# A change to a kernel

A Trainium2 kernel in raw Bass. Each change is traced through the code before it is run; then its result is given, and at the end why.

## The inputs

From the reference program:

~~~python
D_MODEL = 1024
BATCH = 1
SEQ = 256
DEPTH = 2
D_MIX = D_MODEL
D_ATTN = D_MIX // 2
D_CONV = D_MIX - D_ATTN
N_HEADS = 4
QK_NOPE = 128
QK_ROPE = 64
V_HEAD = D_ATTN // N_HEADS
Q_LORA = 256
KV_LORA = 128
CONV_WIDTH = 3
D_IN = Q_LORA + KV_LORA + QK_ROPE + 3 * D_CONV
ROPE_BASE = 10000.0
Q_BLOCK = 128
D_FF = 2816
N_EXPERTS = 8
TOP_K = 2
D_FF_EXPERT = 3584
N_DENSE = (DEPTH + 1) // 2
N_MOE = DEPTH // 2
RMS_EPS = 1e-6
LN_EPS = 1e-5
DEEPNORM_ALPHA = (2 * DEPTH) ** 0.25
DEEPNORM_BETA = (8 * DEPTH) ** -0.25
ADA_INIT_SCALE = 0.1
kernel_name = "hybrid_mla_shortconv_moe_deepnorm_adaln"
_drawn_inputs = setup_inputs
def setup_inputs(seed: int = 0) -> dict:
    key = jax.random.key(seed)
    ks = iter(jax.random.split(key, 32))
    nrm = lambda shape, std: jax.random.normal(next(ks), shape, jnp.float32) * std
    gain = lambda shape: 1.0 + nrm(shape, 0.01)
    L = DEPTH
    x = nrm((BATCH, SEQ, D_MODEL), 1.0)
    c = nrm((BATCH, D_MODEL), 1.0)
    positions = (jnp.arange(SEQ, dtype=jnp.int32)[None, :]
                 + jax.random.randint(next(ks), (BATCH, 1), 0, 1024, dtype=jnp.int32))
    b_ada = nrm((L, 6, D_MODEL), 0.01)
    b_ada = b_ada.at[:, 2].add(1.0).at[:, 5].add(1.0).reshape(L, 6 * D_MODEL)
    return {
        "x": x,
        "c": c,
        "positions": positions,
        "w_in": nrm((L, D_MODEL, D_IN), D_MODEL ** -0.5),
        "q_norm_g": gain((L, Q_LORA)),
        "kv_norm_g": gain((L, KV_LORA)),
        "w_uq": nrm((L, Q_LORA, N_HEADS * (QK_NOPE + QK_ROPE)), Q_LORA ** -0.5),
        "w_ukv": nrm((L, KV_LORA, N_HEADS * (QK_NOPE + V_HEAD)), KV_LORA ** -0.5),
        "conv_w": nrm((L, CONV_WIDTH, D_CONV), CONV_WIDTH ** -0.5),
        "mix_norm_g": gain((L, D_MIX)),
        "w_o": nrm((L, D_MIX, D_MODEL), D_MIX ** -0.5 * DEEPNORM_BETA),
        "w_ada": nrm((L, D_MODEL, 6 * D_MODEL), D_MODEL ** -0.5 * ADA_INIT_SCALE),
        "b_ada": b_ada,
        "ln1_g": gain((L, D_MODEL)),
        "ln1_b": nrm((L, D_MODEL), 0.01),
        "ln2_g": gain((L, D_MODEL)),
        "ln2_b": nrm((L, D_MODEL), 0.01),
        "ffn_w_gate": nrm((N_DENSE, D_MODEL, D_FF), D_MODEL ** -0.5),
        "ffn_w_up": nrm((N_DENSE, D_MODEL, D_FF), D_MODEL ** -0.5),
        "ffn_w_down": nrm((N_DENSE, D_FF, D_MODEL), D_FF ** -0.5 * DEEPNORM_BETA),
        "moe_router_w": nrm((N_MOE, D_MODEL, N_EXPERTS), D_MODEL ** -0.5),
        "moe_router_b": nrm((N_MOE, N_EXPERTS), 0.01),
        "moe_w_gate": nrm((N_MOE, N_EXPERTS, D_MODEL, D_FF_EXPERT), D_MODEL ** -0.5),
        "moe_w_up": nrm((N_MOE, N_EXPERTS, D_MODEL, D_FF_EXPERT), D_MODEL ** -0.5),
        "moe_w_down": nrm((N_MOE, N_EXPERTS, D_FF_EXPERT, D_MODEL), D_FF_EXPERT ** -0.5 * DEEPNORM_BETA),
    }
def setup_inputs(seed=0):
    import zlib
    import numpy as np
    out = dict(_drawn_inputs(seed))
    spreads = {}
    factors = {'q_norm_g': 6.894,
     'kv_norm_g': 8.0,
     'mix_norm_g': 8.0,
     'ln1_g': 2.713,
     'ln2_g': 3.415,
     'moe_router_b': 31.567,
     'ln2_b': 2.863}
    for name, (base, spread) in spreads.items():
        noise = np.random.default_rng([zlib.crc32(name.encode()), seed]).standard_normal(out[name].shape)
        drawn = base * np.exp(spread * noise) if base else spread * noise
        out[name] = __import__('jax').numpy.asarray(drawn.astype(out[name].dtype))
    for name, factor in factors.items():
        out[name] = (out[name] * factor).astype(out[name].dtype)
    return out
~~~

## The kernel

This version passes the check below. Parts that the changes do not touch are left out, as marked.

~~~python
from contextlib import ExitStack
import numpy as np
import concourse.bass as bass
from concourse import mybir
F32 = mybir.dt.float32
F32R = mybir.dt.float32r
I32 = mybir.dt.int32
ALU = mybir.AluOpType
ACT = mybir.ActivationFunctionType
AX_X = mybir.AxisListType.X
P = 128
D = 1024
KC = D // P
T = 256
TT = T // P
L = 2
HEADS, NOPE, ROPE, VH = 4, 128, 64, 128
# ... lines 18 to 20 left out
D_CONV = 512
CC = D_CONV // P
FF = 2816
FF_STEPS = FF // 256
E = 8
FE = 3584
E_STEPS = FE // 512
# ... lines 28 to 30 left out
ALPHA = float((2 * L) ** 0.25)
# ... lines 32 to 35 left out
RING = 7
SLOT = 4096
RING_PAD = 224
HALF_PAD = 128
UNIT = 1024
SRING = 4
ERING = 6
# ... lines 43 to 45 left out
FF_UNITS = 6 * (FF_STEPS - 1) + 2
E_UNITS = 12 * E_STEPS
# ... lines 48 to 52 left out
PRM = L * sum(rows for _, rows in SMALL)
PRM_LOADS = len(SMALL)
VECS = 6
# ... lines 56 to 72 stand in the diff
        scale = 2.0 ** (bits - 1 - np.floor(np.log2(abs(rest))))
        part = float(np.floor(rest * scale) / scale)
        parts.append(part)
# ... lines 76 to 82 left out
def trunk(nc, a, out):
    with ExitStack() as ctx:
        def sb(name, shape, dt=F32, stack=ctx):
            return stack.enter_context(nc.sbuf_tensor(name, shape, dt))
# ... lines 87 to 90 left out
        ps = ctx.enter_context(nc.psum_tensor("ps", [P, 8, 512], F32))
        sb("ring_pad", [P, RING_PAD])
        ring = ExitStack()
        raw = [sb(f"raw{k}", [P, SLOT], stack=ring) for k in range(RING)]
# ... lines 95 to 97 left out
        x_sb = sb("x_sb", [P, TT, D], stack=x_both)
# ... lines 99 to 101 left out
        yv = sb("yv", [P, TT, D])
        h_t = sb("h_t", [P, KC, T])
        ln_g = sb("ln_g", [P, D])
        ln_b = sb("ln_b", [P, D])
        gate1 = sb("gate1", [P, D])
# ... lines 107 to 112 left out
        att_tmp = sb("att_tmp", [P, D], stack=front)
# ... lines 114 to 116 left out
        ident = sb("ident", [P, P])
        c_col = sb("c_col", [P, KC])
        ones = sb("ones", [P, P])
        causal = sb("causal", [P, P])
        before = sb("before", [P, P])
# ... lines 122 to 129 left out
        logit = sb("logit", [P, TT, E], stack=route)
# ... lines 131 to 134 left out
        chosen = sb("chosen", [P, TT, E], stack=route)
# ... lines 136 to 138 left out
        cnt = sb("cnt", [P, 3, 2 * E], stack=route)
# ... lines 140 to 159 left out
        eps = sb("eps", [P, 3])
# ... lines 161 to 167 left out
        gstd = sb("gstd", [P, 2, TT])
        grr = sb("grr", [P, 2, TT])
# ... lines 170 to 192 left out
        qr = sb("qr", [P, TT, HEADS, ROPE], stack=mix)
        qr_t = sb("qr_t", [P, 2, T], stack=mix)
        late = ExitStack()
        qn_t = sb("qn_t", [P, HEADS, T], stack=late)
        kn_t = sb("kn_t", [P, HEADS, T], stack=late)
# ... lines 198 to 202 left out
        cv = sb("cv", [P, CC, T], stack=late)
        late.close()
        hx_lo1 = sb("hx_lo1", [P, KC // 2, T], F32R, mix)
        cu = sb("cu", [P, CC, T + 2], stack=mix)
# ... lines 207 to 213 stand in the diff
        sq = h_t[:, 0:CC, :]
# ... lines 215 to 235 left out
        e_hi = [w_hi[:, k, :] for k in range(SRING)]
        e_hi += [hx_lo0[:, :, :].rearrange("p c t -> p (c t)"), e_hi5[:, :]]
        xg_hi, xg_lo, xg = h_hi[:, :, 0:P], h_lo[:, :, 0:P], h_t[:, :, 0:P]
        slot_full = [sem(f"slot_full{k}") for k in range(RING)]
# ... lines 240 to 243 left out
        unit_hi, unit_lo, unit_used = sem("unit_hi"), sem("unit_lo"), sem("unit_used")
# ... lines 245 to 247 left out
        dve_order, act_order = sem("dve_order"), sem("act_order")
        bank7_full, bank7_free = sem("bank7_full"), sem("bank7_free")
# ... lines 250 to 256 left out
        gb_ready, gc_ready, cu_ready = sem("gb_ready"), sem("gc_ready"), sem("cu_ready")
        ssq_ready, rms_ready, zn_ready = sem("ssq_ready"), sem("rms_ready"), sem("zn_ready")
        znt_mm, znt_ready = sem("znt_mm"), sem("znt_ready")
        qn_mm, kn_mm, qr_mm, v_mm = sem("qn_mm"), sem("kn_mm"), sem("qr_mm"), sem("v_mm")
        qn_ready, kn_ready, qr_ready, v_ready = (sem("qn_ready"), sem("kn_ready"), sem("qr_ready"),
                                                 sem("v_ready"))
        qrt_mm, qrt_ready = sem("qrt_mm"), sem("qrt_ready")
        score_mm, max_ready, exp_ready, prob_ready = (sem("score_mm"), sem("max_ready"), sem("exp_ready"),
                                                      sem("prob_ready"))
        pt_mm, pt_ready = sem("pt_mm"), sem("pt_ready")
        conv_ready, conv_sq, conv_scaled = sem("conv_ready"), sem("conv_sq"), sem("conv_scaled")
        gstd_ready, grr_ready = sem("gstd_ready"), sem("grr_ready")
        yc_mm, yc_ready = sem("yc_mm"), sem("yc_ready")
        attn_mm, attn_sq, attn_scaled, ya_mm = sem("attn_mm"), sem("attn_sq"), sem("attn_scaled"), sem("ya_mm")
# ... lines 271 to 276 left out
        place_mm, plan_ready = sem("place_mm"), sem("plan_ready")
# ... lines 278 to 304 left out
        for l in range(L):
# ... lines 306 to 315 left out
                                 (2 * 768, 2 * 768 + 1024, 1, a["w_ukv"][l].rearrange("(c p) n -> p c n", p=P))], (v_mm, l + 1))
# ... lines 317 to 323 stand in the diff
                for s in range(FF_STEPS + 1):
                    if s < FF_STEPS:
                        cols = slice(s * 256, (s + 1) * 256)
# ... lines 327 to 340 left out
        for n, (name, parts, _) in enumerate(loads):
# ... lines 342 to 349 left out
        def wait_load(eng, name):
            eng.wait_ge(slot_full[place_of[name]], full_at[name])
        def moe_slot(m):
            return (L0 + m) % RING
        def moe_full(i, m):
            k = moe_slot(m)
            nth = sum(1 for q in range(m) if moe_slot(q) == k) + 1
            return i * (16 * (E_LOADS // RING)) + (filled[k] + 16 * nth)
        e_loads = []
        for j in range(E_STEPS + 1):
            if j < E_STEPS:
                e_loads += [("g", j), ("u", j)]
# ... lines 362 to 368 stand in the diff
                return ht_ready, HT[v] + c + 1
# ... lines 370 to 376 left out
        def bank7(use):
            return BANK7.index(use)
        def prm_col(l, name, k=0, n=1):
            base = PRM_AT[name] + l * dict(SMALL)[name] + k
            return prm[:, base:base + n]
        block = ctx.enter_context(nc.Block())
        @block.sync
        def _(sp):
# ... lines 385 to 468 left out
        def _(act):
            count = [0]
            def link(ins):
                count[0] += 1
                ins.then_inc(act_order, 1)
                act.wait_ge(act_order, count[0])
# ... lines 475 to 483 left out
            def drain_ada(l, vec, part=0):
                use = bank7(("ada", l, vec, part))
                act.wait_ge(bank7_full, use + 1)
                if vec in GATES:
                    act.activation((gate1 if vec == 2 else gate2)[:, part * 512:(part + 1) * 512], ps[:, 7, :],
                                   ACT.Copy).then_inc(bank7_free, 1)
                elif (l, vec) in TURNED:
                    row = {0: 0, 1: 1, 3: 2}[vec]
                    for c in range(4):
                        block = ps[:, 7, c * P:(c + 1) * P]
                        e = act.activation(block, block, ACT.Copy, accum_out=modc[:, l, row, 4 * part + c:4 * part + c + 1])
                    e.then_inc(bank7_free, 1)
                else:
                    row = {0: 0, 1: 1, 3: 2, 4: 3}[vec]
                    one = vec in (1, 4)
                    act.activation(modc[:, l, row, :], ps[:, 7, 0:KC], ACT.Identity,
                                   bias=ones[:, 0:1] if one else eps[:, 2:3]).then_inc(bank7_free, 1)
                k = l * VECS + vec
                if part == ada_parts(l, vec) - 1 and k + 2 < L * VECS:
                    ada_init(k + 2)
# ... lines 504 to 543 left out
            def mixer(l):
# ... lines 545 to 552 left out
                def unit(n):
                    name, at, g = mix_weight(l, n)
                    if at == 0:
                        wait_load(act, name)
                    if n >= MRING:
                        act.wait_ge(mix_used, g - MRING + 1)
                    act.activation(w_mix[:, n % MRING, :], slot_of(name)[:, at:at + UNIT], ACT.Copy).then_inc(mix_hi, 1)
# ... lines 560 to 590 left out
                act.activation(gc_t[:, :, :].rearrange("p c t -> p (c t)"), ps[:, 2:4, :].rearrange("p b n -> p (b n)"),
                               ACT.Copy).then_inc(gc_ready, 1)
# ... lines 593 to 598 left out
                act.activation(kr_t[:, :, :].rearrange("p a t -> p (a t)"), ps[:, 6, :], ACT.Copy).then_inc(znt_ready, 1)
                unit(11)
                ln_rows(2 * l)
                if l == 0:
                    drain_ada(0, 2, 0)
                else:
                    drain_ada(1, 4)
                act.wait_ge(qn_mm, l + 1)
                act.activation(qn_t[:, :, :].rearrange("p c t -> p (c t)"), ps[:, 2:4, :].rearrange("p b n -> p (b n)"),
# ... lines 608 to 622 stand in the diff
                    for h in range(HEADS):
# ... lines 624 to 654 stand in the diff
                    act.wait_ge(ff0_mm, 1)
                else:
                    act.wait_ge(unit_used, ff_first_unit(s) + 4)
                    act.wait_ge(hid_done, s)
                act.activation(sil[:, :], ps[:, 0, :], ACT.Silu).then_inc(silu_done, 1)
            def ff_hid(s):
                act.wait_ge(hid_done, s + 1)
                if s >= 1:
                    act.wait_ge(unit_used, ff_first_unit(s + 1))
                act.activation(hid_hi[:, :].rearrange("p (f n) -> p f n", f=4), hid, ACT.Copy).then_inc(hid_hi_ready, 1)
            def ff_unit(name, lo, u):
                if lo == 0:
                    wait_load(act, name)
                if u >= ERING:
                    act.wait_ge(unit_used, u - ERING + 1)
                act.activation(f_hi[u % ERING], slot_of(name)[:, lo:lo + UNIT], ACT.Copy).then_inc(unit_hi, 1)
# ... lines 671 to 685 left out
            for s in range(FF_STEPS + 1):
# ... lines 687 to 703 left out
                    ff_silu(s)
# ... lines 705 to 718 stand in the diff
            layer_std(2, 1)
            modulate(3, 1, 2, None, 1)
            for t in range(TT):
                act.wait_ge(xn_ready, TT * 2 + t + 1)
                act.dma_start(xn_rows[t * P:(t + 1) * P, :], yv[:, t, :]).then_inc(rows_stored, 16)
            act.wait_ge(rel_ready, 1)
            act.activation(expo[:, :, :], expo[:, :, :], ACT.Exp).then_inc(expo_ready, 1)
            def gathered(i):
                act.wait_ge(xg_mm, i + 1)
                for c in range(KC // 2):
                    e = act.activation(xg[:, c, :], ps[:, 5, c * P:(c + 1) * P], ACT.Identity,
                                       scale=modf[:, 3, 1, c:c + 1], bias=modf[:, 3, 0, c:c + 1])
                e.then_inc(xg_ready, 1)
                act.wait_ge(xg_ready, i + 1)
                act.activation(xg_hi[:, 0:KC // 2, :], xg[:, 0:KC // 2, :], ACT.Copy).then_inc(xg_hi_ready, 1)
# ... lines 734 to 736 left out
            def turned(i, part):
                act.wait_ge(xg_mm, i + 1)
                for c in range(4 * part, 4 * part + 4):
                    e = act.activation(xg[:, c, :], ps[:, 5 + c // 4, (c % 4) * P:(c % 4 + 1) * P], ACT.Identity,
                                       scale=modf[:, 3, 1, c:c + 1], bias=modf[:, 3, 0, c:c + 1])
# ... lines 742 to 823 left out
        def _(dve):
            count = [0]
            def link(ins):
                count[0] += 1
                ins.then_inc(dve_order, 1)
                dve.wait_ge(dve_order, count[0])
            def ada_part(l, n, first, last):
                k, name, kh = ADA_ORDER.index(("ada", l, n)), ("ada", l, n), n % 2
                w = slot_of(name).rearrange("p (c n) -> p c n", c=4)
                acc = ada_acc[:, (k // 2) % 2, :]
                for c in range(first, last):
                    if c == 0:
                        if k < EARLY:
                            dve.wait_ge(half_full[k], 16)
                        else:
                            wait_load(dve, name)
                        if kh == 0:
                            dve.wait_ge(ada_set, k // 2 + 1)
                        else:
                            dve.wait_ge(ada_summed, k)
                    if c == 2 and k < EARLY:
                        wait_load(dve, name)
                    if c == 3 and k in PE_ROWS:
                        continue
                    ins = dve.scalar_tensor_tensor(acc, w[:, c, :], c_act[:, 4 * kh + c:4 * kh + c + 1], acc, ALU.mult, ALU.add)
                    if c < (2 if k in PE_ROWS else 3):
                        link(ins)
                    else:
                        ins.then_inc(ada_summed, 1)
            def ada(l, n):
                ada_part(l, n, 0, 4)
# ... lines 855 to 927 left out
            def mixer(l, behind):
# ... lines 929 to 931 left out
                def unit(n):
                    name, at, g = mix_weight(l, n)
                    dve.wait_ge(mix_hi, g + 1)
                    dve.tensor_tensor(low_of(name)[:, at:at + UNIT], slot_of(name)[:, at:at + UNIT],
                                      w_mix[:, n % MRING, :].bitcast(F32), ALU.subtract).then_inc(mix_lo, 1)
# ... lines 937 to 943 left out
                unit(0)
# ... lines 945 to 950 stand in the diff
                    dve.tensor_scalar(zn[:, t, 0:Q_LORA], ps[:, 4 + t, 0:Q_LORA], rrms[:, 0, t:t + 1], None, ALU.mult)
# ... lines 952 to 956 left out
                link(dve.memset(kr[:, :, :, :, :], 0.0))
# ... lines 958 to 976 stand in the diff
                    cos = trig[:, 0, t:t + 1, :].to_broadcast([P, HEADS, HALF])
                    sin = trig[:, 1, t:t + 1, :].to_broadcast([P, HEADS, HALF])
# ... lines 979 to 1000 stand in the diff
                dve.wait_ge(conv_ready, l + 1)
# ... lines 1002 to 1022 stand in the diff
                    p = p0 if t == 0 else p1
# ... lines 1024 to 1056 stand in the diff
            def ff_unit(name, lo, u):
                dve.wait_ge(unit_hi, u + 1)
                dve.tensor_tensor(low_of(name)[:, lo:lo + UNIT], slot_of(name)[:, lo:lo + UNIT],
                                  f_hi[u % ERING].bitcast(F32), ALU.subtract).then_inc(unit_lo, 1)
# ... lines 1061 to 1100 left out
            def gated_ff(t, half, cols):
                if t == 1 and half == 1:
                    dve.wait_ge(unit_used, FF_UNITS)
# ... lines 1104 to 1114 left out
            def moe_lo(i, k):
                m = k // 4
                dve.wait_ge(unit_hi, i * E_UNITS + (FF_UNITS + k + 1))
# ... lines 1118 to 1126 stand in the diff
            dve.memset(place[:, :, ITEMS:], -1.0)
            dve.memset(share[:, :, ITEMS:], 0.0)
            dve.tensor_copy(e_no[:, :], slot_no[:, 0:E])
# ... lines 1130 to 1136 stand in the diff
            for t in range(TT):
                dve.tensor_scalar(expo[:, t, :], logit[:, t, :], top[:, t, 0:1], None, ALU.subtract).then_inc(rel_ready, 1) \
                    if t == TT - 1 else dve.tensor_scalar(expo[:, t, :], logit[:, t, :], top[:, t, 0:1], None, ALU.subtract)
# ... lines 1140 to 1153 left out
            dve.tensor_tensor(chosen[:, :, :], chosen[:, :, :], above[:, :, :], ALU.add).then_inc(chosen_ready, 1)
# ... lines 1155 to 1158 left out
            link(dve.reciprocal(exinv[:, :], exsum[:, :]))
            for t in range(TT):
# ... lines 1161 to 1174 stand in the diff
            for r in range(OVER):
                ins = dve.scalar_tensor_tensor(pick[:, r, :], rank[:, :], float(r), cnt[:, 0, E:], ALU.is_equal, ALU.mult)
# ... lines 1177 to 1379 left out
        def _(pe):
# ... lines 1381 to 1414 left out
            def warm(n, bank, l):
                pe.wait_ge(bank7_free, bank7(("ada", l, 2, 0)) + 1)
                for _ in range(n):
                    pe.matmul(ps[:, bank, :], ident[:, :], gate1[:, 0:512], start=True, stop=True)
# ... lines 1419 to 1446 left out
            def mixer(l):
# ... lines 1448 to 1510 left out
                for h in range(HEADS):
# ... lines 1512 to 1529 stand in the diff
                for t in range(TT):
                    keys = P * (t + 1)
                    for h in range(HEADS):
# ... lines 1533 to 1537 left out
                pe.wait_ge(conv_sq, l + 1)
                use_bank7(("ssq_conv", l))
                for t in range(TT):
                    for c in range(CC):
                        m = pe.matmul(ps[:, 7, t:t + 1], sq[:, c, t * P:(t + 1) * P], ones[:, 0:1],
                                      start=(c == 0), stop=(c == CC - 1))
                m.then_inc(bank7_full, 1)
                pe.wait_ge(conv_scaled, l + 1)
# ... lines 1546 to 1580 stand in the diff
                    for c in range(HEADS):
# ... lines 1582 to 1598 stand in the diff
                for f in range(2):
# ... lines 1600 to 1604 left out
            def ff_rows(s, what, bank):
                for k in range(2):
# ... lines 1607 to 1611 left out
                    for f in range(2):
                        for c in range(4):
                            cc, cols = 4 * k + c, slice(f * P, (f + 1) * P)
# ... lines 1615 to 1618 left out
            def ff_down(s):
                pe.wait_ge(hid_lo_ready, s + 1)
                last = s == FF_STEPS - 1
                def part(f, t, half):
# ... lines 1623 to 1670 left out
                    ff_down(s - 1)
# ... lines 1672 to 1680 stand in the diff
                    pe.matmul(o, h_t[:, c, t * P:(t + 1) * P], router_w[:, c, :], start=(c == 0), stop=False)
                m = pe.matmul(o, ones[0:1, :], router_b[:, :], start=False, stop=True)
# ... lines 1683 to 1693 stand in the diff
                    for t in range(TT):
                        m = pe.matmul(ps[:, 5 + c // 4, (c % 4) * P:(c % 4 + 1) * P], yv[:, t, c * P:(c + 1) * P],
# ... lines 1696 to 1707 left out
            pe.wait_ge(bank7_free, len(BANK7))
# ... lines 1709 to 1723 left out
                def unit(k):
                    pe.wait_ge(unit_lo, units + (FF_UNITS + k + 1))
                    at = (k % 4) * UNIT
                    return e_hi[k % ERING], low[moe_slot(k // 4)][:, at:at + UNIT]
# ... lines 1728 to 1825 left out
~~~

## The check

Each version is built for the chip and then run in the instruction-level simulator with its race detector on. The run must end, and the outputs must be finite and agree with the reference within bounds. A version can fail by a data race, a semaphore race, a deadlock, NaN or inf, wrong values, a read of memory that it has not written, or a refusal by the build. The simulator fills memory that was never written with NaN and refuses most reads of bytes that still belong to an earlier tile.

## Change 1, to the kernel above

~~~diff
--- before.py
+++ after.py
@@ -56,17 +56,18 @@
 GATES = (2, 5)
 BANK7 = [("ada", 0, 0, 0), "params", ("ada", 0, 1, 0)]
 PE_ROWS = (1, 2, 3)
-BANK7 += [("ada", 0, 2, 0), ("ada", 0, 2, 1), ("ada", 0, 3, 0), ("ssq_conv", 0), ("ada", 0, 4, 0), ("ssq_attn", 0)]
+BANK7 += [("ada", 0, 2, 0), ("ada", 0, 2, 1), ("ada", 0, 3, 0), ("ssq_conv", 0), ("ssq_attn", 0), ("ada", 0, 4, 0)]
 BANK7 += [("ada", 0, 5, 0), ("ada", 0, 5, 1), ("ada", 1, 0, 0), ("ada", 1, 0, 1), ("ada", 1, 1, 0), ("ada", 1, 1, 1)]
 BANK7 += [("ada", 1, 2, 0), ("ada", 1, 2, 1), ("ada", 1, 3, 0), ("ada", 1, 3, 1), ("ada", 1, 4, 0)]
 TURNED = ((1, 0), (1, 1), (1, 3))
-BANK7 += [("ssq_conv", 1), ("ada", 1, 5, 0), ("ada", 1, 5, 1), ("ssq_attn", 1)]
+BANK7 += [("ssq_conv", 1), ("ssq_attn", 1), ("ada", 1, 5, 0), ("ada", 1, 5, 1)]
 ADA_ORDER = [("ada", l, n) for l in range(L) for n in range(2 * VECS)]
 FF_ADA = [("ada", 0, 10), ("ada", 0, 11)] + [("ada", 1, n) for n in range(FF_STEPS - 2)]
 EARLY = 4
 MIX_UNITS = 12
 MRING = 3
 MIX_ADA = (((5, 6), (7,), (8, 9)), ((), (9, 10), (11,)))
+MIX_FIRST, MIX_LATE = ((4, 5, 6, 7), (9,)), ((8, 9), (10, 11))
 def split2pi():
     parts, rest = [], TWO_PI
     for bits in (8, 9, 9):
@@ -207,7 +208,7 @@
         mix.close()
         hx_hi, hx_lo = (hx_hi0, hx_hi1), (hx_lo0, hx_lo1)
         rp_k = cu[:, 0, 2:].rearrange("p (k t r) -> p k t r", k=4, t=TT)
-        rp_q = cv[:, :, :].rearrange("p k (t h r) -> p k t h r", t=TT, h=HEADS)
+        rp_q = h_t[:, 4:8, :].rearrange("p k (t h r) -> p k t h r", t=TT, h=HEADS)
         p0 = zn[:, :, :].rearrange("p t n -> p (t n)")[:, 0:HEADS * P].rearrange("p (h s) -> p h s", h=HEADS)
         p1, cv_t, a_t = gb_t, gc_t, cv
         p_t0, p_t1 = qn_t, kn_t[:, :, 0:P]
@@ -317,7 +318,7 @@
             for n in MIX_ADA[l][2]:
                 load_ada(l, n)
             load_pe(("oc", l), [(0, SLOT, 4, a["w_o"][l][512:1024, :].rearrange("(c p) n -> p c n", p=P))],
-                    (yc_mm, TT * (l + 1)))
+                    (yc_mm, 3 * (l + 1)))
             load_pe(("oa", l), [(0, SLOT, 4, a["w_o"][l][0:512, :].rearrange("(c p) n -> p c n", p=P))],
                     (ya_mm, 2 * TT * (l + 1)))
             if l == 0:
@@ -362,7 +363,7 @@
             if j >= 1:
                 e_loads.append(("d", j - 1))
         HT, HT2 = (0, 8, 20, 32), (0, 8, 12, 16)
-        XT_BANK = ((0, 2), (2, 5), (0, 2), (0, 2))
+        XT_BANK = ((0, 2), (4, 2), (0, 2), (4, 2))
         ACT_C, DVE_C = (0, 1, 2, 3), (4, 5, 6, 7)
         def chunk_ready(v, t, c):
             if v >= 1 and t == 0:
@@ -608,15 +609,15 @@
                                ACT.Copy).then_inc(qn_ready, 1)
                 if l == 0:
                     drain_ada(0, 2, 1)
+                act.wait_ge(kn_mm, l + 1)
+                act.activation(kn_t[:, :, :].rearrange("p c t -> p (c t)"), ps[:, 4:6, :].rearrange("p b n -> p (b n)"),
+                               ACT.Copy).then_inc(kn_ready, 1)
                 act.wait_ge(v_mm, l + 1)
                 act.activation(v_sb[:, :, :], ps[:, 0:2, :], ACT.Copy).then_inc(v_ready, 1)
                 if l == 0:
                     drain_ada(0, 3)
                 act.wait_ge(conv_ready, l + 1)
                 act.activation(sq[:, :, :], cv[:, :, :], ACT.Square).then_inc(conv_sq, 1)
-                act.wait_ge(bank7_full, bank7(("ssq_conv", l)) + 1)
-                act.activation(gstd[:, 0, :], ps[:, 7, 0:TT], ACT.Sqrt, scale=1.0 / D_CONV,
-                               bias=eps[:, 0:1]).then_inc(bank7_free, 1)
                 for t in range(TT):
                     act.wait_ge(max_ready, TT * l + t + 1)
                     p = p0 if t == 0 else p1
@@ -624,31 +625,46 @@
                         e = act.activation(p[:, h, :], p[:, h, :], ACT.Exp, scale=SCALE, bias=nmx[:, t, h:h + 1],
                                            accum_out=den[:, t, h:h + 1])
                     e.then_inc(exp_ready, 1)
+                act.wait_ge(bank7_full, bank7(("ssq_conv", l)) + 1)
+                act.activation(gstd[:, 0, :], ps[:, 7, 0:TT], ACT.Sqrt, scale=1.0 / D_CONV,
+                               bias=eps[:, 0:1]).then_inc(bank7_free, 1)
+                def conv_rows(t, half, bank):
+                    return act.activation(yv[:, t, half * 512:(half + 1) * 512], ps[:, bank, :], ACT.Copy,
+                                          scale=grr[:, 0, t:t + 1])
                 act.wait_ge(grr_ready, l + 1)
                 if l >= 1:
                     act.wait_ge(x_ready, TT * 2 * l)
-                for t in range(TT):
-                    act.wait_ge(yc_mm, TT * l + t + 1)
-                    for half, bank in enumerate(((0, 1), (3, 6))[t]):
-                        e = act.activation(yv[:, t, half * 512:(half + 1) * 512], ps[:, bank, :], ACT.Copy,
-                                           scale=grr[:, 0, t:t + 1])
-                    e.then_inc(yc_ready, 1)
-                if l == 0:
-                    drain_ada(0, 4)
-                else:
-                    drain_ada(1, 5, 0)
+                act.wait_ge(yc_mm, 3 * l + 1)
+                conv_rows(0, 0, 0)
+                conv_rows(0, 1, 1).then_inc(yc_ready, 1)
                 act.wait_ge(pt_mm, 3 * l + 1)
-                act.activation(p_t0[:, :, 0:P], ps[:, 0, :].rearrange("p (h q) -> p h q", h=HEADS), ACT.Copy).then_inc(pt_ready, 1)
+                act.activation(p_t0[:, :, 0:P], ps[:, 2, :].rearrange("p (h q) -> p h q", h=HEADS), ACT.Copy).then_inc(pt_ready, 1)
                 act.wait_ge(pt_mm, 3 * l + 3)
-                act.activation(p_t1[:, :, :], ps[:, 3, :].rearrange("p (h q) -> p h q", h=HEADS), ACT.Copy).then_inc(pt_ready, 1)
-                if l == 1:
-                    drain_ada(1, 5, 1)
+                act.activation(p_t1[:, :, :], ps[:, 5, :].rearrange("p (h q) -> p h q", h=HEADS), ACT.Copy).then_inc(pt_ready, 1)
+                act.wait_ge(yc_mm, 3 * l + 2)
+                conv_rows(1, 0, 3).then_inc(yc_ready, 1)
                 act.wait_ge(attn_mm, l + 1)
-                act.activation(sq[:, 0:2, :], ps[:, 2, :].rearrange("p (h q) -> p h q", h=2), ACT.Square)
-                act.activation(sq[:, 2:4, :], ps[:, 4, :].rearrange("p (h q) -> p h q", h=2), ACT.Square).then_inc(attn_sq, 1)
+                act.activation(sq[:, 0:2, :], ps[:, 0, :].rearrange("p (h q) -> p h q", h=2), ACT.Square)
+                act.activation(sq[:, 2:4, :], ps[:, 1, :].rearrange("p (h q) -> p h q", h=2), ACT.Square).then_inc(attn_sq, 1)
+                act.wait_ge(yc_mm, 3 * l + 3)
+                conv_rows(1, 1, 6).then_inc(yc_ready, 1)
                 act.wait_ge(bank7_full, bank7(("ssq_attn", l)) + 1)
                 act.activation(gstd[:, 1, :], ps[:, 7, 0:TT], ACT.Sqrt, scale=1.0 / 512,
                                bias=eps[:, 0:1]).then_inc(bank7_free, 1)
+                if l == 0:
+                    drain_ada(0, 4)
+                else:
+                    drain_ada(1, 5, 0)
+                    moe_hi(0, 0)
+                    moe_hi(0, 1)
+                    drain_ada(1, 5, 1)
+            def moe_hi(i, k):
+                m = k // 4
+                if k % 4 == 0:
+                    act.wait_ge(slot_full[moe_slot(m)], moe_full(i, m))
+                act.wait_ge(unit_used, i * E_UNITS + (FF_UNITS + k - ERING + 1))
+                act.activation(e_hi[k % ERING], raw[moe_slot(m)][:, (k % 4) * UNIT:(k % 4 + 1) * UNIT],
+                               ACT.Copy).then_inc(unit_hi, 1)
             mixer(0)
             def ff_silu(s):
                 if s == 0:
@@ -705,14 +721,7 @@
                 if s == 4:
                     ln_rows(1)
             mixer(1)
-            def moe_hi(i, k):
-                m = k // 4
-                if k % 4 == 0:
-                    act.wait_ge(slot_full[moe_slot(m)], moe_full(i, m))
-                act.wait_ge(unit_used, i * E_UNITS + (FF_UNITS + k - ERING + 1))
-                act.activation(e_hi[k % ERING], raw[moe_slot(m)][:, (k % 4) * UNIT:(k % 4 + 1) * UNIT],
-                               ACT.Copy).then_inc(unit_hi, 1)
-            for k in range(4):
+            for k in range(2, 4):
                 moe_hi(0, k)
             layer_std(2, 0)
             modulate(3, 1, 2, None, 0)
@@ -945,6 +954,15 @@
                 unit(1)
                 halve(1)
                 unit(2)
+                first = [(n, c) for n in MIX_FIRST[l] for c in range(4)]
+                late = [(n, c) for n in MIX_LATE[l] for c in range(4)]
+                def sums(todo, n):
+                    for _ in range(n):
+                        v, c = todo.pop(0)
+                        ada_part(l, v, c, c + 1)
+                if l == 0:
+                    sums(first, 4)
+                unit(3)
                 dve.wait_ge(rms_ready, l + 1)
                 link(dve.reciprocal(rrms[:, :, :], rms[:, :, :]))
                 for t in range(TT):
@@ -958,19 +976,24 @@
                 link(rotate(kr[:, :, 0, 0, 0:HALF], kr[:, :, 0, 0, HALF:], ps[:, 4:6, k0:k0 + HALF],
                             ps[:, 4:6, k0 + HALF:k0 + ROPE], trig[:, 0], trig[:, 1], [rp_k[:, k] for k in range(4)]))
                 dve.tensor_copy(kr[:, :, 1, 1, :], kr[:, :, 0, 0, :]).then_inc(zn_ready, 1)
-                sums = [(n, c) for n in ((4,) if l == 0 else ()) + MIX_ADA[l][0] + MIX_ADA[l][1] for c in range(4)]
-                for n in range(3, MIX_UNITS):
+                if l == 0:
+                    sums(first, 1)
+                for n in range(4, MIX_UNITS):
+                    if n == 9:
+                        sums(first, 3 if l == 0 else 1)
                     unit(n)
-                    if l == 0:
-                        ada_part(0, sums[n - 3][0], sums[n - 3][1], sums[n - 3][1] + 1)
+                    if l == 0 or n >= 9:
+                        sums(first, 1)
                     elif n in (5, 8):
                         residual(1, n // 3 - 1)
-                for n, c in sums[MIX_UNITS - 3 if l == 0 else 0:]:
-                    ada_part(l, n, c, c + 1)
                 dve.wait_ge(mix_used, MIX_UNITS * (l + 1))
                 dve.wait_ge(gc_ready, l + 1)
                 dve.tensor_tensor(cu[:, :, 2:], ps[:, 0:2, :].rearrange("p b (c t) -> p (b c) t", c=2), gc_t[:, :, :],
                                   ALU.mult).then_inc(cu_ready, 1)
+                dve.wait_ge(cu_ready, l + 1)
+                for c in range(CC):
+                    dve.tensor_scalar(cv[:, c, :], cu[:, c, 2:], prm_col(l, "conv_w", 2 * CC + c), None, ALU.mult).then_inc(dve_order, 1)
+                count[0] += CC
                 dve.wait_ge(qr_mm, l + 1)
                 q = ps[:, 6, :].rearrange("p (t h r) -> p t h r", t=TT, h=HEADS)
                 for t in range(TT):
@@ -979,22 +1002,14 @@
                     ins = rotate(qr[:, t, :, 0:HALF], qr[:, t, :, HALF:], q[:, t, :, 0:HALF], q[:, t, :, HALF:],
                                  cos, sin, [rp_q[:, k, t] for k in range(4)])
                 ins.then_inc(qr_ready, 1)
-                dve.wait_ge(kn_mm, l + 1)
-                dve.tensor_copy(kn_t[:, :, :].rearrange("p c t -> p (c t)"),
-                                ps[:, 4:6, :].rearrange("p b n -> p (b n)")).then_inc(kn_ready, 1)
-                dve.wait_ge(qrt_mm, l + 1)
-                dve.tensor_copy(qr_t[:, :, :].rearrange("p c t -> p (c t)"), ps[:, 6, :]).then_inc(qrt_ready, 1)
-                dve.wait_ge(cu_ready, l + 1)
-                dve.wait_ge(qr_ready, l + 1)
-                for c in range(CC):
-                    dve.tensor_scalar(cv[:, c, :], cu[:, c, 2:], prm_col(l, "conv_w", 2 * CC + c), None, ALU.mult).then_inc(dve_order, 1)
-                count[0] += CC
                 for j in (1, 0):
                     dve.wait_ge(dve_order, count[0])
                     for c in range(CC):
                         dve.scalar_tensor_tensor(cv[:, c, :], cu[:, c, j:j + T], prm_col(l, "conv_w", j * CC + c),
                                                  cv[:, c, :], ALU.mult, ALU.add).then_inc(dve_order, 1)
                     count[0] += CC
+                dve.wait_ge(qrt_mm, l + 1)
+                dve.tensor_copy(qr_t[:, :, :].rearrange("p c t -> p (c t)"), ps[:, 6, :]).then_inc(qrt_ready, 1)
                 dve.wait_ge(dve_order, count[0])
                 dve.wait_ge(gb_ready, l + 1)
                 dve.tensor_tensor(cv[:, :, :], cv[:, :, :], gb_t[:, :, :], ALU.mult).then_inc(conv_ready, 1)
@@ -1002,21 +1017,19 @@
                 for c in range(CC):
                     ins = dve.tensor_scalar(cv_t[:, c, :], cv[:, c, :], prm_col(l, "mix_norm_g", 4 + c), None, ALU.mult)
                 ins.then_inc(conv_scaled, 1)
-                for n in MIX_ADA[l][2]:
-                    ada(l, n)
+                sums(late, 1)
                 dve.wait_ge(score_mm, TT * l + 1)
                 mask = causal[:, :].rearrange("p (a s) -> p a s", a=1).to_broadcast([P, HEADS, P])
                 link(dve.tensor_tensor(p0[:, :, :], ps[:, 2, :].rearrange("p (h s) -> p h s", h=HEADS), mask, ALU.add))
                 link(dve.tensor_reduce(mx[:, 0, :], p0[:, :, :], AX_X, ALU.max))
                 dve.tensor_scalar(nmx[:, 0, :], mx[:, 0, :], -SCALE, None, ALU.mult).then_inc(max_ready, 1)
+                sums(late, 1)
                 dve.wait_ge(score_mm, TT * l + 2)
                 s1 = ps[:, 4:6, :].rearrange("p b (h s) -> p (b h) s", h=2)
                 dve.tensor_copy(p1[:, :, 0:P], s1[:, :, 0:P])
                 link(dve.tensor_tensor(p1[:, :, P:T], s1[:, :, P:T], mask, ALU.add))
                 link(dve.tensor_reduce(mx[:, 1, :], p1[:, :, :], AX_X, ALU.max))
                 dve.tensor_scalar(nmx[:, 1, :], mx[:, 1, :], -SCALE, None, ALU.mult).then_inc(max_ready, 1)
-                dve.wait_ge(bank7_free, bank7(("ssq_conv", l)) + 1)
-                dve.reciprocal(grr[:, 0, :], gstd[:, 0, :]).then_inc(grr_ready, 1)
                 for t in range(TT):
                     dve.wait_ge(exp_ready, TT * l + t + 1)
                     link(dve.reciprocal(rden[:, t, :], den[:, t, :]))
@@ -1024,33 +1037,44 @@
                     for h in range(HEADS):
                         ins = dve.tensor_scalar(p[:, h, :], p[:, h, :], rden[:, t, h:h + 1], None, ALU.mult)
                     ins.then_inc(prob_ready, 1)
+                    if t == 0:
+                        sums(late, 1)
+                dve.wait_ge(bank7_free, bank7(("ssq_conv", l)) + 1)
+                dve.reciprocal(grr[:, 0, :], gstd[:, 0, :]).then_inc(grr_ready, 1)
+                sums(late, 1)
                 dve.wait_ge(pt_mm, 3 * l + 2)
-                dve.tensor_copy(p_t0[:, :, P:T], ps[:, 1, :].rearrange("p (h q) -> p h q", h=HEADS)).then_inc(pt_ready, 1)
-                dve.wait_ge(attn_mm, l + 1)
-                dve.wait_ge(attn_sq, l + 1)
-                for h in range(HEADS):
-                    ins = dve.tensor_scalar(a_t[:, h, :], ps[:, 2 + 2 * (h // 2), (h % 2) * T:(h % 2 + 1) * T],
-                                            prm_col(l, "mix_norm_g", h), None, ALU.mult)
-                ins.then_inc(attn_scaled, 1)
-                dve.wait_ge(yc_ready, TT * (l + 1))
+                dve.tensor_copy(p_t0[:, :, P:T], ps[:, 4, :].rearrange("p (h q) -> p h q", h=HEADS)).then_inc(pt_ready, 1)
+                def conv_part(t):
+                    dve.wait_ge(yc_ready, 3 * l + (1, 3)[t])
+                    link(dve.tensor_tensor(yv[:, t, :], yv[:, t, :], gate1[:, :], ALU.mult))
+                    link(dve.scalar_tensor_tensor(yv[:, t, :], x_sb[:, t, :], ALPHA, yv[:, t, :], ALU.mult, ALU.add))
                 if l >= 1:
                     dve.wait_ge(x_ready, TT * 2 * l)
                 dve.wait_ge(bank7_free, bank7(("ada", l, 2, 1)) + 1)
-                for t in range(TT):
-                    link(dve.tensor_tensor(yv[:, t, :], yv[:, t, :], gate1[:, :], ALU.mult))
-                    link(dve.scalar_tensor_tensor(yv[:, t, :], x_sb[:, t, :], ALPHA, yv[:, t, :], ALU.mult, ALU.add))
+                sums(late, 2)
+                dve.wait_ge(conv_sq, l + 1)
+                dve.wait_ge(attn_mm, l + 1)
+                for h in range(HEADS):
+                    ins = dve.tensor_scalar(a_t[:, h, :], ps[:, h // 2, (h % 2) * T:(h % 2 + 1) * T],
+                                            prm_col(l, "mix_norm_g", h), None, ALU.mult)
+                ins.then_inc(attn_scaled, 1)
+                sums(late, len(late))
+                conv_part(0)
+                conv_part(1)
                 dve.wait_ge(bank7_free, bank7(("ssq_attn", l)) + 1)
                 link(dve.reciprocal(grr[:, 1, :], gstd[:, 1, :]))
                 def gated(t, half, cols):
+                    if t == 0 and half == 1:
+                        behind(1)
                     dve.wait_ge(ya_mm, 2 * TT * l + 2 * t + half + 1)
-                    link(dve.scalar_tensor_tensor(att_tmp[:, cols], ps[:, (0, 5)[t] + half, :], grr[:, 1, t:t + 1],
+                    link(dve.scalar_tensor_tensor(att_tmp[:, cols], ps[:, (4, 2)[t] + half, :], grr[:, 1, t:t + 1],
                                                   gate1[:, cols], ALU.mult, ALU.mult))
                     link(dve.tensor_tensor(yv[:, t, cols], yv[:, t, cols], att_tmp[:, cols], ALU.add))
                 fold(2 * l + 1)
                 behind(0)
                 layer_norm(2 * l, 0, gated)
                 normalise(2 * l, 0)
-                behind(1)
+                behind(2)
                 layer_norm(2 * l, 1, gated)
                 normalise(2 * l, 1)
                 modulate(2 * l + 1, l, 2, None, 1)
@@ -1118,9 +1142,9 @@
                 part = slice((k % 4) * UNIT, (k % 4 + 1) * UNIT)
                 dve.tensor_tensor(low[moe_slot(m)][:, part], raw[moe_slot(m)][:, part],
                                   e_hi[k % ERING].bitcast(F32), ALU.subtract).then_inc(unit_lo, 1)
-            def head_lo(t):
-                moe_lo(0, 2 * t)
-                moe_lo(0, 2 * t + 1)
+            def head_lo(part):
+                for k in ((0, 1), (2,), (3,))[part]:
+                    moe_lo(0, k)
             mixer(1, head_lo)
             for ap in (pads[:], cnt[:]):
                 dve.memset(ap, 0.0)
@@ -1130,7 +1154,7 @@
             dve.wait_ge(bank7_free, len(BANK7))
             residual(2, 0)
             dve.wait_ge(logit_mm, 1)
-            link(dve.tensor_copy(logit[:, :, :], ps[:, 4, 0:TT * E].rearrange("p (t e) -> p t e", t=TT)))
+            link(dve.tensor_copy(logit[:, :, :], ps[:, 0, 0:TT * E].rearrange("p (t e) -> p t e", t=TT)))
             for t in range(TT):
                 ins = dve.max(top[:, t, :], logit[:, t, :])
             link(ins)
@@ -1161,14 +1185,14 @@
                 ins = dve.tensor_scalar(share[:, t, 0:E], expo[:, t, :], exinv[:, t:t + 1], None, ALU.mult)
             link(ins)
             dve.wait_ge(place_mm, 1)
-            pos = ps[:, 4, 64:64 + TT * E].rearrange("p (t e) -> p t e", t=TT)
+            pos = ps[:, 0, 64:64 + TT * E].rearrange("p (t e) -> p t e", t=TT)
             link(dve.scalar_tensor_tensor(place[:, :, 0:E], pos, 1.0, chosen[:, :, :], ALU.add, ALU.mult))
             link(dve.tensor_scalar(place[:, :, 0:E], place[:, :, 0:E], -1.0, None, ALU.add))
             def build_sel(i):
                 for t in range(TT):
                     ins = dve.tensor_scalar(sel[:, t, :], slot_no[:, :], place[:, t, bass.ds(i, 1)], None, ALU.is_equal)
                 ins.then_inc(sel_ready, 1)
-            link(dve.tensor_scalar(cnt[:, 0, E:], ps[:, 4, 64 + TT * E:64 + TT * E + E], float(P), None, ALU.is_gt))
+            link(dve.tensor_scalar(cnt[:, 0, E:], ps[:, 0, 64 + TT * E:64 + TT * E + E], float(P), None, ALU.is_gt))
             build_sel(0)
             prefix(0, 1, 2, lambda k, back: cnt[:, k, E - back:2 * E - back])
             link(dve.tensor_tensor(rank[:, :], cnt[:, 1, E:], cnt[:, 0, E:], ALU.subtract))
@@ -1512,18 +1536,18 @@
                     m = pe.matmul(ps[:, 4 + h // 2, (h % 2) * T:(h % 2 + 1) * T], ukv[:, h, 0:NOPE], ckv_t[:, :],
                                   start=True, stop=True)
                 m.then_inc(kn_mm, 1)
+                pe.wait_ge(qr_ready, l + 1)
+                for k in range(2):
+                    for t in range(TT):
+                        m = pe.transpose(ps[:, 6, k * T + t * P:k * T + (t + 1) * P],
+                                         qr[:, t, 2 * k:2 * k + 2, :].rearrange("p h r -> p (h r)"), ident[:, :])
+                m.then_inc(qrt_mm, 1)
                 pe.wait_ge(cu_ready, l + 1)
                 for t in range(TT):
                     m = pe.matmul(ps[:, t, :], ckv_t[:, t * P:(t + 1) * P], ukv[:, :, NOPE:], start=True, stop=True)
                 m.then_inc(v_mm, 1)
                 if l == 0:
                     ada(0, 3)
-                pe.wait_ge(qr_ready, l + 1)
-                for k in range(2):
-                    for t in range(TT):
-                        m = pe.transpose(ps[:, 6, k * T + t * P:k * T + (t + 1) * P],
-                                         qr[:, t, 2 * k:2 * k + 2, :].rearrange("p h r -> p (h r)"), ident[:, :])
-                m.then_inc(qrt_mm, 1)
                 pe.wait_ge(qn_ready, l + 1)
                 pe.wait_ge(kn_ready, l + 1)
                 pe.wait_ge(qrt_ready, l + 1)
@@ -1546,35 +1570,27 @@
                 pe.wait_ge(v_ready, l + 1)
                 wait_load(pe, ("oc", l))
                 oc = slot_of(("oc", l)).rearrange("p (c n) -> p c n", c=4)
-                for t in range(TT):
-                    for half, bank in enumerate(((0, 1), (3, 6))[t]):
-                        for c in range(CC):
-                            m = pe.matmul(ps[:, bank, :], cv_t[:, c, t * P:(t + 1) * P], oc[:, c, half * 512:(half + 1) * 512],
-                                          start=(c == 0), stop=(c == CC - 1))
-                    m.then_inc(yc_mm, 1)
-                if l == 0:
-                    ada(0, 4)
-                else:
-                    ada(1, 5, 0)
-                pe.wait_ge(prob_ready, TT * l + 1)
-                pe.wait_ge(yc_ready, TT * l + 1)
+                def conv_rows(t, half, bank):
+                    for c in range(CC):
+                        m = pe.matmul(ps[:, bank, :], cv_t[:, c, t * P:(t + 1) * P], oc[:, c, half * 512:(half + 1) * 512],
+                                      start=(c == 0), stop=(c == CC - 1))
+                    return m
+                conv_rows(0, 0, 0)
+                conv_rows(0, 1, 1).then_inc(yc_mm, 1)
+                for t, bank, s in ((0, 2, 0), (1, 4, 0), (1, 5, 1)):
+                    pe.wait_ge(prob_ready, TT * l + t + 1)
+                    for h in range(HEADS):
+                        m = pe.transpose(ps[:, bank, h * P:(h + 1) * P], (p0, p1)[t][:, h, s * P:(s + 1) * P], ident[:, :])
+                    m.then_inc(pt_mm, 1)
+                conv_rows(1, 0, 3).then_inc(yc_mm, 1)
+                pe.wait_ge(pt_ready, 3 * (l + 1))
+                pe.wait_ge(yc_ready, 3 * l + 1)
                 for h in range(HEADS):
-                    m = pe.transpose(ps[:, 0, h * P:(h + 1) * P], p0[:, h, :], ident[:, :])
-                m.then_inc(pt_mm, 1)
-                pe.wait_ge(prob_ready, TT * l + 2)
-                pe.wait_ge(yc_ready, TT * l + 2)
-                for bank, s in ((1, 0), (3, 1)):
-                    for h in range(HEADS):
-                        m = pe.transpose(ps[:, bank, h * P:(h + 1) * P], p1[:, h, s * P:(s + 1) * P], ident[:, :])
-                    m.then_inc(pt_mm, 1)
-                if l == 1:
-                    ada(1, 5, 1)
-                pe.wait_ge(pt_ready, 3 * (l + 1))
-                for h in range(HEADS):
-                    bank, o = 2 + 2 * (h // 2), (h % 2) * T
+                    bank, o = h // 2, (h % 2) * T
                     pe.matmul(ps[:, bank, o:o + T], v_sb[:, 0, h * VH:(h + 1) * VH], p_t0[:, h, :], start=True, stop=False)
                     m = pe.matmul(ps[:, bank, o + P:o + T], v_sb[:, 1, h * VH:(h + 1) * VH], p_t1[:, h, :], start=False, stop=True)
                 m.then_inc(attn_mm, 1)
+                conv_rows(1, 1, 6).then_inc(yc_mm, 1)
                 pe.wait_ge(attn_sq, l + 1)
                 use_bank7(("ssq_attn", l))
                 for t in range(TT):
@@ -1582,17 +1598,26 @@
                         m = pe.matmul(ps[:, 7, t:t + 1], sq[:, c, t * P:(t + 1) * P], ones[:, 0:1],
                                       start=(c == 0), stop=(c == HEADS - 1))
                 m.then_inc(bank7_full, 1)
+                if l == 1:
+                    ada(1, 5, 0)
                 pe.wait_ge(attn_scaled, l + 1)
                 wait_load(pe, ("oa", l))
                 oa = slot_of(("oa", l)).rearrange("p (c n) -> p c n", c=4)
                 for t in range(TT):
                     for half in range(2):
+                        if t == 1 and half == 1:
+                            pe.wait_ge(yc_ready, 3 * l + 2)
                         for c in range(4):
                             if t == 1 and half == 1 and c == 2:
                                 turn_input(2 * l + 1, 0)
-                            m = pe.matmul(ps[:, (0, 5)[t] + half, :], a_t[:, c, t * P:(t + 1) * P],
+                            m = pe.matmul(ps[:, (4, 2)[t] + half, :], a_t[:, c, t * P:(t + 1) * P],
                                           oa[:, c, half * 512:(half + 1) * 512], start=(c == 0), stop=(c == 3))
                         m.then_inc(ya_mm, 1)
+                        if t == 0 and half == 0:
+                            if l == 0:
+                                ada(0, 4)
+                            else:
+                                ada(1, 5, 1)
             mixer(0)
             def ff_first(t, what):
                 w = slot_of(("gu", 0))[:, what * 2048:(what + 1) * 2048].rearrange("p (c n) -> p c n", c=KC)
@@ -1672,9 +1697,9 @@
             mixer(1)
             pe.wait_ge(rt_loaded, 32)
             for t in range(TT):
-                o = ps[:, 4, t * E:(t + 1) * E]
+                o = ps[:, 0, t * E:(t + 1) * E]
                 if t == 1:
-                    warm(3, 0, 1)
+                    warm(3, 1, 1)
                     turn_input(3, 1)
                 for c in range(KC):
                     pe.wait_ge(*chunk_ready(3, t, c))
@@ -1683,11 +1708,11 @@
             m.then_inc(logit_mm, 1)
             warm(2, 3, 1)
             pe.wait_ge(chosen_ready, 1)
-            pe.matmul(ps[:, 4, 64:64 + E], before[:, :], chosen[:, 0, :], start=True, stop=True)
-            pe.matmul(ps[:, 4, 64 + E:64 + 2 * E], before[:, :], chosen[:, 1, :], start=True, stop=False)
-            pe.matmul(ps[:, 4, 64 + E:64 + 2 * E], ones[:, :], chosen[:, 0, :], start=False, stop=True)
-            pe.matmul(ps[:, 4, 64 + 2 * E:64 + 3 * E], ones[:, :], chosen[:, 0, :], start=True, stop=False)
-            pe.matmul(ps[:, 4, 64 + 2 * E:64 + 3 * E], ones[:, :], chosen[:, 1, :], start=False, stop=True).then_inc(place_mm, 1)
+            pe.matmul(ps[:, 0, 64:64 + E], before[:, :], chosen[:, 0, :], start=True, stop=True)
+            pe.matmul(ps[:, 0, 64 + E:64 + 2 * E], before[:, :], chosen[:, 1, :], start=True, stop=False)
+            pe.matmul(ps[:, 0, 64 + E:64 + 2 * E], ones[:, :], chosen[:, 0, :], start=False, stop=True)
+            pe.matmul(ps[:, 0, 64 + 2 * E:64 + 3 * E], ones[:, :], chosen[:, 0, :], start=True, stop=False)
+            pe.matmul(ps[:, 0, 64 + 2 * E:64 + 3 * E], ones[:, :], chosen[:, 1, :], start=False, stop=True).then_inc(place_mm, 1)
             def gather(i):
                 pe.wait_ge(sel_ready, i + 1)
                 for c in range(KC):
~~~

### Trace

1. Hunks in order.
 - `BANK7`: `ssq_attn` moves ahead of `("ada",0,4,0)` and ahead of `("ada",1,5,*)`. `MIX_FIRST` and `MIX_LATE` are new.
 - `rp_q` moves from `cv` to `h_t[:, 4:8, :]`.
 - The `oc` slot release becomes `yc_mm` 3(l+1).
 - `XT_BANK`: v=1 and v=3 become (4,2).
 - ACT: takes over the `kn_t` copy, runs `gstd` after the exponentials, splits the conv rows in three, reads attention from banks 0 and 1, moves the drains, and issues `moe_hi` 0 and 1 inside `mixer(1)`.
 - DVE: spreads the ada sums, runs `unit(3)` early and the conv taps earlier, replaces the `attn_sq` wait by `conv_sq`, adds `conv_part`, and makes three `behind` calls.
 - `head_lo` splits into three parts. Logit and place move to bank 0.
 - PE: `qrt` goes before v; conv is split in three; pt, attn and ya use new banks.

2. Does bank 7 keep one order on PE and ACT? For l=0, PE runs ada(0,3), ssq_conv, ssq_attn, then ada(0,4) after the first ya half. ACT drains (0,3), conv `gstd`, attn `gstd`, then (0,4). For l=1 both run conv, attn, (1,5,0), (1,5,1). All agree with the list.

3. Are all the sums consumed? `first` at l=0 has 16 entries: 4 + 1, then 8 for n=4..11, plus 3 at n=9, total 16. At l=1 it has 4: one before unit 9, then one each at 9, 10 and 11. `late` has 8: 1+1+1+1+2 = 6, then `len(late)` = 2. No pop runs on an empty list. For n=8, c=0 needs `ada_set` 5, given by `ada_init(4)` in `drain_ada(0, 2, 1)`, which ACT runs before `kn_t`. Vector 6 gets its accumulator from `drain_ada(0, 4)`, before FF needs it.

4. Is `rp_q` in `h_t[:, 4:8]` safe? It is 4 x 256 elements, as in `cv`. The rotation follows `dve.wait_ge(mix_used, MIX_UNITS * (l + 1))`, so PE is done with the mix inputs; `sq` is only chunks 0 to 3. The early tap writes to `cv` lie behind the same wait and `cu_ready`. `count[0] += CC` counts four real increments, and the loop over `j` waits for them. Closed.

5. qrt and kn. PE waits `qr_ready` before v; DVE reaches the rotation after `cu_ready`, needing only `qr_mm`, which the printed waits do not put behind v. The transposes reuse bank 6 after the rotation has read it. ACT copies banks 4:6 after `kn_mm`, and PE waits `kn_ready` before scoring into 4 and 5. Closed.

6. Conv rows and transposes, l=0. PE: conv t0 into 0 and 1 (after `v_ready`), `yc_mm`=1. The transposes go into 2, 4, 5, with `pt_mm` 1, 2, 3. ACT reads bank 2 at 1 and bank 5 at 3, DVE bank 4 at 2: separate banks. `prob_ready` protects the old scores in 2, 4 and 5. Conv t1 half 0 goes into 3 (`yc_mm`=2). PE then waits `pt_ready` 3 and `yc_ready` 1 and writes attention into 0 and 1, which ACT has emptied by then. Conv t1 half 1 goes into 6, emptied under `qrt_ready`. ACT waits yc 1, pt 1, pt 3, yc 2, attn, yc 3, the order PE gives. For l=1 the bases are 3 and the same sequence holds; no cycle appears.

7. ya banks. t0 uses 4 and 5, free after `pt_ready`; t1 uses 2 and 3, with `yc_ready` 3l+2 ahead of bank 3. DVE reads `(4, 2)[t] + half`, matching. With `XT_BANK` taken as a base per t, t0 turns through 4 and 5 after its gated reads, and t1 through 2 and 3. `turn_input` is left out, so this rests on that layout.

8. MoE head. `moe_hi` is defined before `mixer(0)` is called. DVE's `behind(0)` needs units 0 and 1; `behind(1)` needs unit 2, which ACT issues after `drain_ada(1,5,1)`. PE produces that drain after the first ya half, without waiting for DVE's gated work. No cycle is seen. Layer 0's own `behind` now receives 0, 1, 2; its body is left out.

9. Who covers `fold(2 * l + 1)` at l=0? Its wait directly before is `bank7(("ssq_attn", l)) + 1`. Earlier that count included `("ada",0,4,0)`; now it does not. If `fold` reads vector 4's `modc` without its own wait, the read races with `drain_ada(0, 4)`. The body of `fold` is left out, so this stays open and decides nothing alone.

10. Attention evacuation. ACT waits `attn_mm`, then squares `ps[:, 0, :]` and `ps[:, 1, :]`. DVE formerly waited both `attn_mm` and `attn_sq`, so its reads followed the squares. Now it waits `conv_sq` and `attn_mm`, and reads `ps[:, h // 2, ...]`: heads 0 and 1 in bank 0, 2 and 3 in bank 1, on all 128 partitions. Does `conv_sq` order these? It was incremented before the exponentials, far before the attention squares. Does `attn_mm` order them? It releases both engines at once.

11. Does any other printed wait separate them? Between `attn_mm` and the scaling, DVE waits for nothing from ACT. PE's wait on `attn_sq` comes after. `cv` itself is protected, since the conv square is finished; bytes of PSUM are only read by both. But the Trainium skill's PSUM page says that any two different engines touching one bank and quadrant at once raise `PSUM_COLLISION`, a ScalarE read with a VectorE read included, and that the readers mostly get wrong data. If both engines are already waiting at `attn_mm`, they start on bank 0 together.

12. Logit and place in bank 0 follow `attn_sq` and `attn_scaled` through PE's own order; `warm(3, 1, 1)` writes bank 1, equally emptied. DVE reads bank 0 consistently. Closed.

13. Weighing. Slot counts, accumulation and banks elsewhere close. The riskiest change is the dropped `attn_sq` wait: no printed line separates the ACT and DVE reads of banks 0 and 1, in both layers, beginning in layer 0. Second is the lost cover of `fold(1)`, dependent on unseen lines. Both would appear as an unordered access. If the detector does not count two reads of a bank and `fold` waits itself, the version would run through. The forecast leans to a PSUM bank conflict.

Verdict before the run: it fails with a data race (chance of passing: 48 in 100).

### Result

The version failed with a data race.

~~~text
PsumBankConflict: PSUM bank conflict (core 0): Activation READ(ps) and the earlier DVE READ(ps) both use PSUM bank 0, partitions 0-31, and nothing orders them: the earlier instruction is DVE instruction #140 and engine Activation is only synchronized with DVE instructions through #136.
Prior Instruction I-3148 : DVE TensorScalarPtr out=[dt.float32@cv_set+256:[[1024, 128], [1, 256]]] in=[dt.float32@ps_set+256:[[4096, 128], [1, 256]], dt.float32@prm_set+7:[[110, 128], [1, 1]]] op0=AluOpType.mult reverse0=False op1=AluOpType.bypass reverse1=False apply_transpose=False is_tensor_scalar_addr=False is_scalar_tensor_tensor=False is_tensor_tensor_scan=False negate_second_output=False 
Current Instruction I-959 : ACT Activation wait:S[attn_mm]>=1 out=[dt.float32@h_t_set:[[2048, 128], [1, 512]]] in=[dt.float32@ps_set:[[4096, 128], [1, 512]], 0, 1, 0] func=ActivationFunctionType.Square 
~~~

## Trying a fix

Step 10 found it: I-959 is ACT's square of `ps[:, 0, :]`, released by `attn_mm` 1, and I-3148 is DVE #140, the head 1 scaling from bank 0. ACT knows DVE only through #136; `conv_sq` orders neither read. Step 9's uncovered `fold` is likely the same slip.

~~~diff
--- before.py
+++ after.py
@@ -1053,6 +1053,6 @@
                 dve.wait_ge(bank7_free, bank7(("ada", l, 2, 1)) + 1)
                 sums(late, 2)
-                dve.wait_ge(conv_sq, l + 1)
                 dve.wait_ge(attn_mm, l + 1)
+                dve.wait_ge(attn_sq, l + 1)
                 for h in range(HEADS):
                     ins = dve.tensor_scalar(a_t[:, h, :], ps[:, h // 2, (h % 2) * T:(h % 2 + 1) * T],
@@ -1071,4 +1071,5 @@
                                                   gate1[:, cols], ALU.mult, ALU.mult))
                     link(dve.tensor_tensor(yv[:, t, cols], yv[:, t, cols], att_tmp[:, cols], ALU.add))
+                dve.wait_ge(bank7_free, bank7(("ada", l, 4, 0)) + 1)
                 fold(2 * l + 1)
                 behind(0)
~~~

`attn_sq` follows both squares, and ACT's earlier conv square of `cv`, so it also covers the dropped `conv_sq`. ACT reaches it without needing `attn_scaled`. The added `bank7_free` wait restores vector 4's drain before `fold`; its sums precede it and PE makes it after one ya half, so no cycle shows. Hidden faults in the left-out turns, buffer aliases or MoE head remain the main risk. Chance of passing: 76 in 100.

The patched version passed the check.

The run confirms that the order through `attn_sq` cures the reported fault in the simulator; the patched version was not run on a chip. It gives up overlap: DVE waits for both squares, though bank 0 could be scaled after its own. The wait before `fold` was a guess at left-out lines, no run tested it alone, and it may be more order than needed. In layer 1, `BANK7` makes it redundant.

## Why change 1 failed

The rule is in the Trainium skill's PSUM page: two different engines on one bank and quadrant need an order, two reads included. A shared wait on the matmul gives none. Before the change, DVE's `attn_sq` wait kept its scaling behind ACT's squares. The page reports `PSUM_COLLISION` and mostly wrong data, so on a chip the values read could be wrong whenever the reads overlap.

The trace in hindsight. Steps 10 and 11 decided it and hold: the lost `attn_sq` wait and the rule on two reads. The recounts of step 3 hold too: 4 + 1 + 8 + 3 = 16 and 1 + 1 + 1 + 1 + 2 + 2 = 8.

Step 13's doubt whether the detector counts two reads is settled: it does. Its "in both layers" follows from the printed lines, which both layers run; the message reports layer 0.

Step 9's second suspicion, the lost cover of `fold(1)`, rests on left-out lines. The patched version adds a wait there, so its pass does not show whether one was needed. Step 7 rested on the unseen `turn_input`, and step 8 partly on layer 0's unseen `behind`; the patched version passed with both as the change left them.

To carry over. When a wait between a ScalarE reader and a VectorE reader of PSUM is dropped because both only read, check whether they touch the same bank and quadrant. A shared wait on the producing matmul does not order the two readers.
